# Reordering the ScalarE and VectorE streams of `dn_sample` (convolution, SiLU gating, step rates, output gate)

A Trainium2 kernel in raw Bass, reviewed for correctness before it was run.

## The reference

~~~python
import jax, jax.numpy as jnp
from jax import lax
import numpy as np
D_MODEL = 1024
BATCH = 1
SEQ = 1024
DEPTH = 2
DEC_BATCH = 8
DEC_SEQ = 8
PAST_LEN = 8192
PAGE_SIZE = 128
N_MIXERS = 2
N_ATT_LAYERS = (DEPTH + 1) // 2
N_DN_LAYERS = DEPTH // 2
EPS = 1e-6
N_HEADS = 8
HEAD_DIM = D_MODEL // N_HEADS
N_KV_HEADS = 2
GROUP = N_HEADS // N_KV_HEADS
ATT_WIDTH = N_HEADS * HEAD_DIM
IDX_HEADS = 8
IDX_DIM = 64
TOPK_MAX = 256
Q_BLOCK = 128
ATT_SIZES = (ATT_WIDTH, N_KV_HEADS * HEAD_DIM, N_KV_HEADS * HEAD_DIM, IDX_HEADS * IDX_DIM, IDX_DIM, IDX_HEADS, ATT_WIDTH)
ATT_IN = 2 * ATT_WIDTH + 2 * N_KV_HEADS * HEAD_DIM + IDX_HEADS * IDX_DIM + IDX_DIM + IDX_HEADS
DN_HEADS = 8
DN_DK = 128
DN_DV = 128
DN_WIDTH = DN_HEADS * DN_DV
CONV_W = 4
CONV_DIM = 2 * DN_HEADS * DN_DK + DN_WIDTH
CHUNK = 64
DN_IN = CONV_DIM + DN_WIDTH + 2 * DN_HEADS
kernel_name = 'dsa_gated_deltanet_hybrid_step'
def _rms_norm(x, gain):
    xf = x.astype(jnp.float32)
    y = xf * lax.rsqrt(jnp.mean(xf * xf, axis=-1, keepdims=True) + EPS)
    return (y * gain.astype(jnp.float32)).astype(x.dtype)
def _l2norm(x):
    xf = x.astype(jnp.float32)
    return xf * lax.rsqrt(jnp.sum(xf * xf, axis=-1, keepdims=True) + EPS)
def _split(p, sizes):
    offs, acc = [], 0
    for s in sizes[:-1]:
        acc += s
        offs.append(acc)
    return jnp.split(p, offs, axis=-1)
def _gather_rows(rows, idx):
    return jax.vmap(lambda r, i: r[i])(rows, idx)
def _gated_out(o, gate, w_out):
    return (o * jax.nn.silu(gate)) @ w_out
def _att_project(xn, w_in, q_gain, k_gain, ik_gain):
    B, T, _ = xn.shape
    q, k, v, iq, ik, iw, gate = _split(xn @ w_in, ATT_SIZES)
    q = _rms_norm(q.reshape(B, T, N_HEADS, HEAD_DIM), q_gain) * (HEAD_DIM ** -0.5)
    k = _rms_norm(k.reshape(B, T, N_KV_HEADS, HEAD_DIM), k_gain)
    v = v.reshape(B, T, N_KV_HEADS, HEAD_DIM)
    iq = iq.reshape(B, T, IDX_HEADS, IDX_DIM)
    ik = _rms_norm(ik, ik_gain)
    iw = iw * (IDX_HEADS ** -0.5 * IDX_DIM ** -0.5)
    return q, k, v, iq, ik, iw, gate
def _indexer_topk(iq, iw, ik, q_pos, topk):
    L = ik.shape[1]
    s = jnp.einsum('bthd,bld->bthl', iq.astype(jnp.float32), ik.astype(jnp.float32))
    score = jnp.einsum('bth,bthl->btl', iw.astype(jnp.float32), jax.nn.relu(s))
    admissible = jnp.arange(L)[None, None, :] <= q_pos[None, :, None]
    score = jnp.where(admissible, score, -jnp.inf)
    _, idx = lax.top_k(score, topk)
    return idx, idx <= q_pos[None, :, None]
def _sparse_attend(q, k_sel, v_sel, valid):
    B, T = q.shape[:2]
    qg = q.reshape(B, T, N_KV_HEADS, GROUP, HEAD_DIM).astype(jnp.float32)
    logits = jnp.einsum('btgrd,btkgd->btgrk', qg, k_sel.astype(jnp.float32))
    logits = jnp.where(valid[:, :, None, None, :], logits, -jnp.inf)
    p = jax.nn.softmax(logits, axis=-1)
    o = jnp.einsum('btgrk,btkgd->btgrd', p, v_sel.astype(jnp.float32))
    return o.reshape(B, T, ATT_WIDTH).astype(q.dtype)
def _att_prompt(q, k, v, iq, iw, ik):
    B, S = q.shape[:2]
    nb = S // Q_BLOCK
    topk = min(TOPK_MAX, S // 4)
    def to_blocks(a):
        return jnp.swapaxes(a.reshape(B, nb, Q_BLOCK, *a.shape[2:]), 0, 1)
    def block(args):
        qb, iqb, iwb, pos = args
        idx, valid = _indexer_topk(iqb, iwb, ik, pos, topk)
        return _sparse_attend(qb, _gather_rows(k, idx), _gather_rows(v, idx), valid)
    pos = jnp.arange(S).reshape(nb, Q_BLOCK)
    out = lax.map(block, (to_blocks(q), to_blocks(iq), to_blocks(iw), pos))
    return jnp.swapaxes(out, 0, 1).reshape(B, S, ATT_WIDTH)
def _att_sample(q, k, v, iq, iw, ik, cache_k, cache_v, cache_idx_k, page_table, layer):
    B, T = q.shape[:2]
    past = page_table.shape[1] * PAGE_SIZE
    ik_past = cache_idx_k[page_table][..., layer, :].reshape(B, past, IDX_DIM)
    ik_all = jnp.concatenate([ik_past.astype(ik.dtype), ik], axis=1)
    q_pos = past + jnp.arange(T)
    idx, valid = _indexer_topk(iq, iw, ik_all, q_pos, min(TOPK_MAX, (past + T) // 4))
    in_past = idx < past
    pidx = jnp.minimum(idx, past - 1)
    phys = jax.vmap(lambda pt, pg: pt[pg])(page_table, pidx // PAGE_SIZE)
    off = pidx % PAGE_SIZE
    nidx = jnp.clip(idx - past, 0, T - 1)
    def select(cache, new):
        old = cache[phys, off][:, :, :, layer]
        return jnp.where(in_past[..., None, None], old.astype(new.dtype), _gather_rows(new, nidx))
    return _sparse_attend(q, select(cache_k, k), select(cache_v, v), valid)
def _short_conv(x, buf, w):
    T = x.shape[1]
    xp = jnp.concatenate([buf.astype(x.dtype), x], axis=1)
    y = sum(xp[:, i:i + T] * w[i] for i in range(CONV_W))
    return jax.nn.silu(y), xp[:, T:]
def _gated_delta_chunked(q, k, v, g, beta, S0):
    B, T, H, _ = q.shape
    n = -(-T // CHUNK)
    pad = n * CHUNK - T
    def blocks(a):
        a = jnp.pad(a, [(0, 0), (0, pad)] + [(0, 0)] * (a.ndim - 2))
        return a.reshape(B, n, CHUNK, H, -1).transpose(1, 0, 3, 2, 4)
    qc, kc, vc = blocks(q), blocks(k), blocks(v)
    gc, bc = blocks(g[..., None])[..., 0], blocks(beta[..., None])[..., 0]
    incl = jnp.tril(jnp.ones((CHUNK, CHUNK), bool))
    strict = jnp.tril(jnp.ones((CHUNK, CHUNK), bool), k=-1)
    eye = jnp.eye(CHUNK, dtype=jnp.float32)
    def step(S, inp):
        qb, kb, vb, gb, bb = inp
        gcum = jnp.cumsum(gb, axis=-1)
        diff = gcum[..., :, None] - gcum[..., None, :]
        decay = jnp.exp(jnp.where(incl, diff, -jnp.inf))
        kk = jnp.einsum('bhid,bhjd->bhij', kb, kb)
        a_mat = bb[..., :, None] * kk * jnp.where(strict, decay, 0.0)
        rhs = bb[..., None] * (vb - jnp.exp(gcum)[..., None] * jnp.einsum('bhcd,bhdv->bhcv', kb, S))
        u = lax.linalg.triangular_solve(eye + a_mat, rhs, left_side=True, lower=True, unit_diagonal=True)
        qk = jnp.einsum('bhid,bhjd->bhij', qb, kb) * decay
        o = jnp.exp(gcum)[..., None] * jnp.einsum('bhcd,bhdv->bhcv', qb, S) + jnp.einsum('bhij,bhjv->bhiv', qk, u)
        glast = gcum[..., -1]
        S_new = jnp.exp(glast)[..., None, None] * S + jnp.einsum(
            'bhcd,bhcv->bhdv', kb * jnp.exp(glast[..., None] - gcum)[..., None], u)
        return S_new, o
    S_fin, o = lax.scan(step, S0, (qc, kc, vc, gc, bc))
    o = o.transpose(1, 0, 3, 2, 4).reshape(B, n * CHUNK, H, -1)[:, :T]
    return o, S_fin
def _dn_branch(xn, S0, conv_buf, w_in, conv_w, A_log, dt_bias, o_gain, w_out):
    B, T, _ = xn.shape
    qkv, z, b, a = _split(xn @ w_in, (CONV_DIM, DN_WIDTH, DN_HEADS, DN_HEADS))
    qkv, new_buf = _short_conv(qkv, conv_buf, conv_w)
    q, k, v = _split(qkv, (DN_HEADS * DN_DK, DN_HEADS * DN_DK, DN_WIDTH))
    q = _l2norm(q.reshape(B, T, DN_HEADS, DN_DK)) * (DN_DK ** -0.5)
    k = _l2norm(k.reshape(B, T, DN_HEADS, DN_DK))
    v = v.reshape(B, T, DN_HEADS, DN_DV).astype(jnp.float32)
    beta = jax.nn.sigmoid(b.astype(jnp.float32))
    g = -jnp.exp(A_log.astype(jnp.float32)) * jax.nn.softplus(a.astype(jnp.float32) + dt_bias.astype(jnp.float32))
    o, S_new = _gated_delta_chunked(q, k, v, g, beta, S0.astype(jnp.float32))
    o = _rms_norm(o, o_gain).astype(xn.dtype).reshape(B, T, DN_WIDTH)
    return _gated_out(o, z, w_out), S_new.astype(S0.dtype), new_buf
def setup_inputs(seed: int = 0) -> dict:
    key = jax.random.key(seed)
    ks = jax.random.split(key, 24)
    n_pages = PAST_LEN // PAGE_SIZE
    n_pool = (5 * DEC_BATCH * n_pages) // 4
    def nrm(k, shape, scale=1.0):
        return scale * jax.random.normal(k, shape, jnp.float32)
    page_table = jax.random.permutation(ks[7], n_pool)[: DEC_BATCH * n_pages].reshape(DEC_BATCH, n_pages).astype(jnp.int32)
    dt = jnp.exp(jax.random.uniform(ks[20], (N_DN_LAYERS, DN_HEADS), jnp.float32, np.log(1e-3), np.log(1e-1)))
    return {
        'x_prompt': nrm(ks[0], (BATCH, SEQ, D_MODEL)),
        'x_sample': nrm(ks[1], (DEC_BATCH, DEC_SEQ, D_MODEL)),
        'cache_k': nrm(ks[2], (n_pool, PAGE_SIZE, N_ATT_LAYERS, N_KV_HEADS, HEAD_DIM)),
        'cache_v': nrm(ks[3], (n_pool, PAGE_SIZE, N_ATT_LAYERS, N_KV_HEADS, HEAD_DIM)),
        'cache_idx_k': nrm(ks[4], (n_pool, PAGE_SIZE, N_ATT_LAYERS, IDX_DIM)),
        'state_dn_S': nrm(ks[5], (DEC_BATCH, N_DN_LAYERS, DN_HEADS, DN_DK, DN_DV), 0.1),
        'state_dn_conv': nrm(ks[6], (DEC_BATCH, N_DN_LAYERS, CONV_W - 1, CONV_DIM)),
        'page_table': page_table,
        'att_norm': 1.0 + nrm(ks[8], (N_ATT_LAYERS, D_MODEL), 0.05),
        'att_w_in': nrm(ks[9], (N_ATT_LAYERS, D_MODEL, ATT_IN), D_MODEL ** -0.5),
        'att_q_gain': 1.0 + nrm(ks[10], (N_ATT_LAYERS, HEAD_DIM), 0.05),
        'att_k_gain': 1.0 + nrm(ks[11], (N_ATT_LAYERS, HEAD_DIM), 0.05),
        'att_ik_gain': 1.0 + nrm(ks[12], (N_ATT_LAYERS, IDX_DIM), 0.05),
        'att_w_out': nrm(ks[13], (N_ATT_LAYERS, ATT_WIDTH, D_MODEL), ATT_WIDTH ** -0.5),
        'dn_norm': 1.0 + nrm(ks[14], (N_DN_LAYERS, D_MODEL), 0.05),
        'dn_w_in': nrm(ks[15], (N_DN_LAYERS, D_MODEL, DN_IN), D_MODEL ** -0.5),
        'dn_conv_w': nrm(ks[16], (N_DN_LAYERS, CONV_W, CONV_DIM), CONV_W ** -0.5),
        'dn_A_log': jnp.log(jax.random.uniform(ks[17], (N_DN_LAYERS, DN_HEADS), jnp.float32, 1.0, 16.0)),
        'dn_dt_bias': dt + jnp.log(-jnp.expm1(-dt)),
        'dn_o_gain': 1.0 + nrm(ks[18], (N_DN_LAYERS, DN_DV), 0.05),
        'dn_w_out': nrm(ks[19], (N_DN_LAYERS, DN_WIDTH, D_MODEL), DN_WIDTH ** -0.5),
    }
def reference(x_prompt, x_sample, cache_k, cache_v, cache_idx_k, state_dn_S, state_dn_conv, page_table,
              att_norm, att_w_in, att_q_gain, att_k_gain, att_ik_gain, att_w_out,
              dn_norm, dn_w_in, dn_conv_w, dn_A_log, dn_dt_bias, dn_o_gain, dn_w_out):
    y_p, y_s = x_prompt, x_sample
    kp, vp, ikp, ks_, vs_, iks = [], [], [], [], [], []
    Sp, cp, Ss, cs = [], [], [], []
    for i in range(DEPTH):
        l = i // N_MIXERS
        if i % N_MIXERS == 0:
            xn = _rms_norm(y_p, att_norm[l])
            q, k, v, iq, ik, iw, gate = _att_project(xn, att_w_in[l], att_q_gain[l], att_k_gain[l], att_ik_gain[l])
            y_p = y_p + _gated_out(_att_prompt(q, k, v, iq, iw, ik), gate, att_w_out[l])
            kp.append(k); vp.append(v); ikp.append(ik)
            xn = _rms_norm(y_s, att_norm[l])
            q, k, v, iq, ik, iw, gate = _att_project(xn, att_w_in[l], att_q_gain[l], att_k_gain[l], att_ik_gain[l])
            o = _att_sample(q, k, v, iq, iw, ik, cache_k, cache_v, cache_idx_k, page_table, l)
            y_s = y_s + _gated_out(o, gate, att_w_out[l])
            ks_.append(k); vs_.append(v); iks.append(ik)
        else:
            xn = _rms_norm(y_p, dn_norm[l])
            B = xn.shape[0]
            S0 = jnp.zeros((B, DN_HEADS, DN_DK, DN_DV), xn.dtype)
            buf0 = jnp.zeros((B, CONV_W - 1, CONV_DIM), xn.dtype)
            out, S_new, buf_new = _dn_branch(xn, S0, buf0, dn_w_in[l], dn_conv_w[l], dn_A_log[l], dn_dt_bias[l], dn_o_gain[l], dn_w_out[l])
            y_p = y_p + out
            Sp.append(S_new); cp.append(buf_new)
            xn = _rms_norm(y_s, dn_norm[l])
            out, S_new, buf_new = _dn_branch(xn, state_dn_S[:, l], state_dn_conv[:, l], dn_w_in[l], dn_conv_w[l], dn_A_log[l], dn_dt_bias[l], dn_o_gain[l], dn_w_out[l])
            y_s = y_s + out
            Ss.append(S_new); cs.append(buf_new)
    k_prompt = jnp.stack(kp, axis=2)
    v_prompt = jnp.stack(vp, axis=2)
    idx_k_prompt = jnp.stack(ikp, axis=2)
    k_sample = jnp.stack(ks_, axis=2)
    v_sample = jnp.stack(vs_, axis=2)
    idx_k_sample = jnp.stack(iks, axis=2)
    dn_S_prompt = jnp.stack(Sp, axis=1)
    dn_conv_prompt = jnp.stack(cp, axis=1)
    dn_S_sample = jnp.stack(Ss, axis=1)
    dn_conv_sample = jnp.stack(cs, axis=1)
    return (y_p, y_s, k_prompt, v_prompt, idx_k_prompt, k_sample, v_sample, idx_k_sample,
            dn_S_prompt, dn_conv_prompt, dn_S_sample, dn_conv_sample)
_drawn_inputs = setup_inputs
def setup_inputs(seed=0):
    import zlib
    import numpy as np
    out = dict(_drawn_inputs(seed))
    spreads = {}
    factors = {'att_q_gain': 8.0}
    for name, (base, spread) in spreads.items():
        noise = np.random.default_rng([zlib.crc32(name.encode()), seed]).standard_normal(out[name].shape)
        drawn = base * np.exp(spread * noise) if base else spread * noise
        out[name] = __import__('jax').numpy.asarray(drawn.astype(out[name].dtype))
    for name, factor in factors.items():
        out[name] = (out[name] * factor).astype(out[name].dtype)
    return out
~~~

## The kernel before

This version passed the check below.

Parts that the change does not touch are left out, as marked.

~~~python
from contextlib import ExitStack
import numpy as np
import concourse.bass as bass
from concourse import mybir
F32 = mybir.dt.float32
I32 = mybir.dt.int32
U32 = mybir.dt.uint32
ALU = mybir.AluOpType
ACT = mybir.ActivationFunctionType
AX = mybir.AxisListType
P = 128
DM = 1024
KT = DM // P
SEQ = 1024
NT = SEQ // P + 1
ROWS = NT * P
DB, DS = 8, 8
NS = DB * DS
PAST = 8192
PAGE = 128
NPG = PAST // PAGE
POOLN = 640
H, G, HD = 8, 2, 128
GRP = H // G
IH, ID = 8, 64
TOPK = 256
EPS = 1e-6
NB = SEQ // P
FREE = TOPK // P
KM = [P * i * (i + 1) // 2 for i in range(NB + 1)]
CONV = 3072
CW_TAPS = 4
BIG = 1e30
Q0, K0, V0 = 0, 1024, 1280
IQ0, IK0, IW0, G0 = 1536, 2048, 2112, 2120
ATT_IN = 3144
GROUPS = ((2, 3), (4, 5, 6, 7))
SEARCH = [(group, k) for group in GROUPS for k in range(32 + len(group))]
TOPK_IN = {"index": (0, 3), "index_late": (3, 6), "sample_scores": (6, 40), "heads": (34 + 32, len(SEARCH))}
SIGN_FROM = 40 - 34
NX = 3 * TOPK // 8
NX_P, NX_B = 55, 93
NX_C = 0
WR = 3
KEYS, RPG = 16, 8
SEQ_ORDER = (0, 1, 4, 5, 2, 3, 6, 7)
NGI = PAST // (KEYS * P)
RING = 8
FRONT = {"tri": "c_tri", "blk": "c_blk", "m1c": "c_m1", "m2c": "c_m2", "lev": "c_lev", "bsel": "c_bsel", "i16": "c_i16", "b16": "c_b16"}
# ... lines 50 to 53 left out
def new_sem(nc, env, name):
    s = nc.alloc_semaphore(name=name)
# ... lines 56 to 164 left out
def index_project(nc, env):
    d, keep = env["dram"], env["keep"]
    NTRIO = NT // 3
    XR = 3
    NEW = DS // 2
    with ExitStack() as ctx:
        def sb(name, shape, dt=F32):
            return ctx.enter_context(nc.sbuf_tensor(name, shape, dt))
# ... lines 173 to 197 left out
        tpb = ctx.enter_context(nc.psum_tensor("tp_x", [P, 2, 4, P], F32))
        ikp = ctx.enter_context(nc.psum_tensor("ik_ps", [P, 2, 512], F32))
        kq = ctx.enter_context(nc.psum_tensor("iq_key_score", [P, 4, 512], F32))
# ... lines 201 to 217 left out
        EARLY, LATE = range(FREE, 5), range(5, NB)
        SHARE = first_duo[EARLY.stop] // 4
# ... lines 220 to 534 left out
def sample_scores(nc, env):
    d, keep = env["dram"], env["keep"]
    HALF = PAST // 2
    NEW = DS // 2
    CW = 512
    RB = 4
    with ExitStack() as ctx:
        def sb(name, shape, dt=F32):
            return ctx.enter_context(nc.sbuf_tensor(name, shape, dt))
# ... lines 544 to 549 left out
        tps = ctx.enter_context(nc.psum_tensor("tps", [P, 2, 4, P], F32))
        sps = ctx.enter_context(nc.psum_tensor("sps", [P, 2, 2, CW], F32))
        rps = ctx.enter_context(nc.psum_tensor("rps", [P, 2, CW], F32))
# ... lines 553 to 562 left out
        NSTEP = 2 * NGI * DB
        NPAIR = NSTEP // 2
        CHUNKS = NSTEP // DB
# ... lines 566 to 673 left out
def head_project(nc, env, between):
    d, keep = env["dram"], env["keep"]
    m, NC, ACC = NT, 5, 6
    QK = (H + G) * HD
    with ExitStack() as ctx:
        def sb(name, shape, dt=F32):
            return ctx.enter_context(nc.sbuf_tensor(name, shape, dt))
# ... lines 681 to 698 left out
        tpb = ctx.enter_context(nc.psum_tensor("tpb", [P, 2, 4, P], F32))
        acc = ctx.enter_context(nc.psum_tensor("acc", [P, ACC, 512], F32))
# ... lines 701 to 709 left out
        NST = 4
        def stored(par, times):
            return 16 * (NST * times + (1 if par == 0 else 0))
        DUO = ((0, 1), (2, 2), (3, 4))
# ... lines 714 to 751 left out
        def _(sp):
# ... lines 753 to 775 left out
            def first_block():
                blk, row = keep["first_blk"], slice(P, 2 * P)
                sp.wait_ge(mm_done, at[m - 1, 1] + 1)
                sp.wait_ge(st[1], stored(1, 1))
                sp.dma_start(blk["q"][:, 0, :, :].rearrange("p a b -> p (a b)"), d["qT_d"][row, :]).then_inc(first_q, 16)
                sp.wait_ge(st[0], stored(0, 2))
                sp.dma_start(blk["q"][:, 1, :, :].rearrange("p a b -> p (a b)"), d["qT_d"][2 * P:3 * P, :]).then_inc(second_q, 16)
                sp.dma_start(blk["gate"][:, 0, :], d["gate_d"][row, :]).then_inc(first_gate, 16)
                sp.dma_start(blk["x"][:, 0, :], d["x_all"][row, :]).then_inc(first_x, 16)
            for n in range(m):
                if n == m - 1:
# ... lines 787 to 1031 left out
def prompt_attend(nc, env, between):
    d, keep = env["dram"], env["keep"]
    ident, kT, v_nat, key_mask, wo = (keep[k] for k in ("ident", "kT", "v_nat", "key_mask", "wo"))
    NH = NB * H
    LR = 3
    OG_AT, Y_AT, RES_AT = 3, 4, 5
    SQUARE_AT, NORM_AT = 3, 6
    with ExitStack() as ctx:
        def sb(name, shape, dt=F32):
            return ctx.enter_context(nc.sbuf_tensor(name, shape, dt))
# ... lines 1042 to 1050 left out
        ring = ctx.enter_context(nc.psum_tensor("ring", [P, 2, SEQ], F32))
        tpb = ctx.enter_context(nc.psum_tensor("tp_blk", [P, 2, 4, P], F32))
        ops = ctx.enter_context(nc.psum_tensor("o_blk", [P, 2, 512], F32))
# ... lines 1054 to 1072 left out
        LAST_HALF = 2 * NB - 1
# ... lines 1074 to 1136 left out
        def _(pool):
            link = chain(pool, pch)
            link(pool.memset(mhalf[:], -0.5))
            def gated(k):
                i, u = divmod(k, 2)
                hh = slice(4 * u, 4 * u + 4)
# ... lines 1143 to 1154 left out
            for k in range(LAST_HALF):
                gated(k)
                if k == 2 * SQUARE_AT + 2:
                    rms(0)
# ... lines 1159 to 1345 left out
KR, EARLY_KEYS = 8, 4
# ... lines 1347 to 1357 left out
def dn_inputs(nc, env, between):
    d, keep = env["dram"], env["keep"]
    ident, xT = keep["ident"], keep["xT"]
    XR = 3
    CH = [(CONV, 512), (CONV + 512, 512), (CONV + 1024, 16)]
    with ExitStack() as ctx:
        def sb(name, shape, dt=F32):
            return ctx.enter_context(nc.sbuf_tensor(name, shape, dt))
# ... lines 1366 to 1379 left out
        acc = ctx.enter_context(nc.psum_tensor("acc_dn", [P, 6, 512], F32))
# ... lines 1381 to 1387 left out
        tp_done, tp_evac = sem("dtp_done"), sem("dtp_evac")
        mm_done, th_ok, gz_ok, ba_ok = sem("dmm_done"), sem("dth_ok"), sem("dgz_ok"), sem("dba_ok")
        ba_done, baT_ok, ba_nat = sem("ba_done"), sem("baT_ok"), sem("ba_nat")
        phys_ok, row_t, row_ok = sem("phys_ok"), sem("sel_row_t"), env["row_ok"]
# ... lines 1392 to 1395 left out
        PAIRS, PRODUCTS = NB // 2, 7
# ... lines 1397 to 1403 left out
        def made(p, r):
            return PRODUCTS * (p - 1) + r + 1
        def gated(n):
            return 2 * n + 2 if n < 2 else 4 * (n // 2) + 3 + n % 2
        def bank(p, k):
# ... lines 1409 to 1459 left out
        def _(pool):
# ... lines 1461 to 1467 left out
            def gain(n):
                pool.wait_ge(th_ok, gated(n))
                if n >= 2:
                    pool.wait_ge(st[n % 2], 16 * (n // 2))
# ... lines 1472 to 1487 left out
        def _(pe):
# ... lines 1489 to 1515 left out
            for p in range(1, PAIRS):
                n, free = 2 * p, (th_ok, 4) if p < 3 else (c21_ok, 1)
                pe.wait_ge(sa_ok, p)
                pe.wait_ge(*free)
# ... lines 1520 to 1532 left out
                product(bank(p, 2), S4, b22, False, True)
                pe.wait_ge(th_ok, 4 * p + 1)
                product(bank(p, 0), tokens(n + 1, half2), T4, True, True)
            pe.wait_ge(c21_ok, 2)
# ... lines 1537 to 1557 left out
        def _(act):
# ... lines 1559 to 1569 left out
            def silu(n, c):
                act.wait_ge(mm_done, 2 * n + c + 1)
                act.activation(th[:, n, c * 512:(c + 1) * 512], acc[:, 2 * n + c, :], ACT.Silu).then_inc(th_ok, 1)
            def silu_own(n, c):
                v = th[:, n % 2, c * 512:(c + 1) * 512]
                act.activation(v, v, ACT.Silu).then_inc(th_ok, 1)
            evac(0)
            evac(1)
# ... lines 1578 to 1587 left out
            for p in range(1, PAIRS):
# ... lines 1589 to 1604 left out
                act.wait_ge(gz_ok, n - 1)
                act.activation(th[:, 0, 0:512], bank(p, 0), ACT.Silu).then_inc(th_ok, 1)
                if n + 5 < NB:
                    square(n + 5)
# ... lines 1609 to 1753 left out
def conv_attend(nc, env, between):
# ... lines 1755 to 1759 left out
    NCH = CONV // P
    YR = 3
    VR, TR = 12, 8
    QT = 16
    NQT = NS // QT
    STRIPS = 4
    QUADS = NS // STRIPS
    DIAG = 32 + H
    PROBS, WEIGH, OUT, AHEAD = 4, 4, 3, 4
    NU = NS + QT + WEIGH + OUT
    PAIRS = NCH // 2
    PRODUCTS = 7
    POINTS = 4 + PRODUCTS * (PAIRS - 1)
    FIRST = 3
    LAST = POINTS - 1
    HEADS_AT, MASKS_AT = 1, 5
    GATES_AT = 2
# ... lines 1777 to 1786 left out
    with ExitStack() as ctx:
        def sb(name, shape, dt=F32):
            return ctx.enter_context(nc.sbuf_tensor(name, shape, dt))
# ... lines 1790 to 1835 left out
        acc2 = ctx.enter_context(nc.psum_tensor("acc_ch2", [P, 512], F32))
        bank = (acc[:, 0, :], acc[:, 1, :], acc2[:])
        tpk = ctx.enter_context(nc.psum_tensor("tpk", [P, 2, 512], F32))
        lgp = ctx.enter_context(nc.psum_tensor("lgp", [P, 512], F32))
        lgt = ctx.enter_context(nc.psum_tensor("lgt", [P, 512], F32))
        op = ctx.enter_context(nc.psum_tensor("op", [P, 512], F32))
# ... lines 1842 to 2177 left out
        def _(dve):
            link = chain(dve, dch)
            dve.wait_ge(cw_t, 1)
            link(dve.tensor_scalar(cw[:], lgt[:, 0:4 * NCH], 0.5, None, ALU.mult))
            def conv(c):
                i = c // 2
                if c < 2:
# ... lines 2185 to 2287 left out
            def copy_probs(t):
# ... lines 2289 to 2296 left out
                dve.tensor_copy(pTn[:, t % 2, :], lgt[0:32, 256:256 + P]).then_inc(pt_ok, 1)
            def gated(t):
                dve.wait_ge(ot_done, t + 1)
                for g in range(G):
# ... lines 2301 to 2304 left out
            def attend(k0, k1):
                for j in range(NU):
                    if not k0 <= point_of[j] < k1:
                        continue
                    for t in range(NQT):
# ... lines 2310 to 2316 left out
                        if j == b + WEIGH + QT - 1 + OUT:
                            gated(t)
            def step_sizes():
                link(dve.tensor_tensor(t1[:], ba[:, :, H:], dtb[:].unsqueeze(1).broadcast_to([P, NB, H]), ALU.add))
# ... lines 2321 to 2332 left out
            dve.tensor_tensor(t4[:], t2x, b21, ALU.subtract).then_inc(t_ok, 1)
            conv(0)
            gates()
            sums12(1)
# ... lines 2337 to 2342 left out
            for i in range(1, PAIRS):
                beside(pair_point(i, 0))
                sums34(i)
                conv(2 * i - 1)
                beside(pair_point(i, 1))
                part1(i)
# ... lines 2349 to 2360 left out
                out12(i)
                conv(2 * i)
                beside(pair_point(i, 6))
                out21(i)
            conv(NCH - 1)
            dve.wait_ge(xs_in, 16)
            dve.wait_ge(ys_done, 1)
# ... lines 2368 to 2371 left out
def dn_sample(nc, env):
    d, keep = env["dram"], env["keep"]
    ident, cw = keep["ident"], keep["conv_w"]
    NCH = CONV // P
    SEG = CW_TAPS - 1 + DS
    NB3 = DB * (CW_TAPS - 1)
    CG = 4
    NG = NCH // CG
    NR = CONV // 512
    with ExitStack() as ctx:
        def sb(name, shape, dt=F32):
            return ctx.enter_context(nc.sbuf_tensor(name, shape, dt))
        def sem(name):
            return new_sem(nc, env, "sm_" + name)
        HW = 256
        WS = 3
# ... lines 2388 to 2412 left out
        tps = ctx.enter_context(nc.psum_tensor("tp_s", [P, 512], F32))
        bps = ctx.enter_context(nc.psum_tensor("ba_ps", [P, 512], F32))
        acc = ctx.enter_context(nc.psum_tensor("acc_s", [P, 2, 512], F32))
        cbp = ctx.enter_context(nc.psum_tensor("cb_ps", [P, 2, 512], F32))
# ... lines 2417 to 2421 left out
        ss_ok, rs_ok, tp_done, xT_ok = (sem(s) for s in ("ss_ok", "rs_ok", "tp_done", "xT_ok"))
        z_done, ba_done, th_ok, z_rd, gz_ok, ba_ok = (sem(s) for s in ("z_done", "ba_done", "th_ok", "z_rd", "gz_ok", "ba_ok"))
        cb_done, cb_ok, mm, x_ok, conv_ok, tanh_ok, silu_ok = (sem(s) for s in ("cb_done", "cb_ok", "mm", "x_ok", "conv_ok", "tanh_ok", "silu_ok"))
        row_ok, tr_done, pad_ok = (sem(s) for s in ("row_ok", "tr_done", "pad_ok"))
# ... lines 2426 to 2433 left out
                    sp.wait_ge(mm, u - WS + 1)
                sp.dma_start(w[u % WS], wv[:, :, u * 512:(u + 1) * 512]).then_inc(w_in[u % WS], 16)
            def load_gates(u):
                sp.dma_start(wz[:, 4 * u:4 * u + 4, :], wv[:, 4 * u:4 * u + 4, CONV:CONV + DM]).then_inc(wz_in[u], 16)
            def store_rows(first, end):
                sp.wait_ge(row_ok, end)
                for i in range(CW_TAPS - 1):
                    for h in range(2):
                        t = h * NS + DS - CW_TAPS + 1 + i
                        sp.dma_start(d["newbuf_s"].rearrange("(b i) (n h j) -> i h b n j", b=DB, h=2, j=HW)[i, h, :, first:end, :],
                                     nat[t:(h + 1) * NS:DS, first * HW:end * HW].rearrange("b (n j) -> b n j", j=HW)).then_inc(nb_out, 16)
            sp.dma_start(cb_n[:], d["state_dn_conv"].rearrange("b l i n -> (b l i) n")).then_inc(cb_in, 16)
            load_gates(0)
            sp.dma_start(d["newbuf_p"].rearrange("i (c p) -> (i c) p", p=P), env["new_buf"]).then_inc(env["stores"]["nb_out"], 16)
            sp.dma_start(go[:], d["dn_o_gain"][0:1, :].partition_broadcast(P)).then_inc(once, 16)
            sp.dma_start(al[:], d["dn_A_log"][0:1, :].partition_broadcast(NS)).then_inc(once, 16)
            sp.dma_start(dtb[:], d["dn_dt_bias"][0:1, :].partition_broadcast(NS)).then_inc(once, 16)
            sp.dma_start(w_ba[:], wv[:, :, CONV + DM:CONV + DM + 16]).then_inc(wb_in, 16)
            for u in range(3, NR):
                load(u)
            load_gates(1)
            sp.wait_ge(env["stores"]["nb_out"], 16)
            for u in range(3):
                sp.wait_ge(env["stores"][f"qkv_out{u}"], 16 * NCH // 3)
            sp.dma_start(keep["qkv_t1"][:], d["qkv_d"][:, :, P:2 * P].rearrange("c e t -> e c t")).then_inc(q1_in, 16)
            store_rows(0, NR // 2)
        @block.gpsimd
        def _(pool):
            link = chain(pool, pch)
            link(pool.memset(mhalf[:], -0.5))
            link(pool.memset(th[NS:, :], 0.0))
            link(pool.memset(keep["qkv_t0"][:, :, NS:], 0.0))
            link(pool.memset(beta[NS:, 0, :], 0.0))
            pool.memset(g[NS:, 0, :], 0.0).then_inc(pad_ok, 1)
            pool.wait_ge(ss_ok, 1)
            link(pool.tensor_scalar(ss[:], ss[:], 1.0 / DM, EPS, ALU.mult, ALU.add))
            pool.tensor_tensor(rs[0:NS, :], ss[:], mhalf[:], ALU.pow).then_inc(rs_ok, 1)
            pool.wait_ge(rs_ok, 2)
            pool.tensor_scalar(rsh[:], rs[:], 0.5, None, ALU.mult).then_inc(rs_ok, 1)
            pool.wait_ge(mm, NR - 1)
            link(pool.memset(keep["home"][:], 0.0))
        @block.tensor
        def _(pe):
            for k in range(KT):
                ins = pe.transpose(tps[:, k * NS:(k + 1) * NS], x[0:NS, k * P:(k + 1) * P], ident[0:NS, 0:NS])
            ins.then_inc(tp_done, 1)
            def buffers():
                pe.wait_ge(cb_in, 16)
                for c in range(NCH):
                    ins = pe.transpose(cbp[:, c // 16, (c % 16) * NB3:(c % 16 + 1) * NB3], cb_n[:, c * P:(c + 1) * P], ident[0:NB3, 0:NB3])
                ins.then_inc(cb_done, 1)
            def project(u):
                pe.wait_ge(w_in[u % WS], 16 * (u // WS + 1))
                if u >= 2:
                    pe.wait_ge(row_ok, u - 1)
                for k in range(KT):
                    for h in range(2):
                        ins = pe.matmul(acc[h * NS:(h + 1) * NS, u % 2, 0:HW], xT[:, k, :], w[u % WS][:, k, h * HW:(h + 1) * HW],
                                        start=(k == 0), stop=(k == KT - 1))
                ins.then_inc(mm, 1)
            def turn(u):
                pe.wait_ge(row_ok, u + 1)
                pe.wait_ge(cb_ok, 1)
                if u >= 2:
                    pe.wait_ge(x_ok, u - 1)
                dst = cbp[:, u % 2, 0:256].rearrange("p (h i t) -> p i h t", h=2, i=2)
                for i in range(2):
                    ins = pe.transpose(dst[:, i], nat[:, u * HW + i * P:u * HW + (i + 1) * P], ident[:])
                ins.then_inc(tr_done, 1)
            def steps():
                pe.wait_ge(wb_in, 16)
                for k in range(KT):
                    ins = pe.matmul(bps[0:NS, 0:16], xT[:, k, :], w_ba[:, k, :], start=(k == 0), stop=(k == KT - 1))
                ins.then_inc(z_done, 1)
            def gates():
                for k in range(KT):
                    if k % 4 == 0:
                        pe.wait_ge(wz_in[k // 4], 16)
                    for h in range(2):
                        ins = pe.matmul(yp[h * NS:(h + 1) * NS, 0, :], xT[:, k, :], wz[:, k, h * 512:(h + 1) * 512], start=(k == 0), stop=(k == KT - 1))
                ins.then_inc(z_done, 1)
            pe.wait_ge(xT_ok, 1)
            for u in range(NR):
                project(u)
                if u == 1:
                    buffers()
                if u >= 1:
                    turn(u - 1)
                if u == 3:
                    steps()
            turn(NR - 1)
            gates()
        @block.scalar
        def _(act):
            act.activation(junk, x[0:NS, :], ACT.Square, accum_out=ss[:]).then_inc(ss_ok, 1)
            for name in ("tri", "blk", "m1c", "m2c", "lev"):
                act.dma_start(keep[name][:].rearrange("p a b -> p (a b)"), d[FRONT[name]]).then_inc(front_in, 16)
            for name in ("bsel", "i16", "b16"):
                act.dma_start(keep[name][:], d[FRONT[name]]).then_inc(front_in, 16)
            act.wait_ge(rs_ok, 3)
            def buffers():
                act.wait_ge(cb_done, 1)
                for u in range(2):
                    c0, c1 = 16 * u, min(NCH, 16 * u + 16)
                    ins = act.copy(xp[:, c0:c1, :, 0:3], cbp[:, u, 0:(c1 - c0) * NB3].rearrange("p (c b i) -> p c b i", b=DB, i=3))
                ins.then_inc(cb_ok, 1)
            def row(u):
                act.wait_ge(mm, u + 1)
                act.mul(nat[:, u * HW:(u + 1) * HW], acc[:, u % 2, 0:HW], rs[:]).then_inc(row_ok, 1)
            def columns(n):
                act.wait_ge(tr_done, n + 1)
                act.copy(xp[:, n * CG:(n + 1) * CG, :, 3:], cbp[:, n % 2, 0:CG * NS].rearrange("p (c b t) -> p c b t", b=DB, t=DS)).then_inc(x_ok, 1)
            def squash(n):
                act.wait_ge(conv_ok, n + 1)
                act.activation(thc[:, n * CG:(n + 1) * CG, :], y[:, n * CG:(n + 1) * CG, :], ACT.Tanh).then_inc(tanh_ok, 1)
            row(0)
            row(1)
            buffers()
            columns(0)
            row(2)
            columns(1)
            row(3)
            columns(2)
            act.wait_ge(z_done, 1)
            act.mul(ba[:], bps[0:NS, 0:16], rs[0:NS, :]).then_inc(ba_ok, 1)
            row(4)
            columns(3)
            act.wait_ge(gb, 1)
            act.activation(beta[0:NS, 0, :], ba[:, 0:H], ACT.Exp, scale=-1.0).then_inc(ga, 1)
            act.activation(al[:], al[:], ACT.Exp)
            act.activation(t2[:], t2[:], ACT.Exp, scale=-1.0).then_inc(ach, 1)
            act.wait_ge(ach, 1)
            act.activation(t2[:], t2[:], ACT.Ln, bias=1.0).then_inc(ga, 1)
            row(5)
            columns(4)
            for n in range(3):
                squash(n)
            columns(5)
            for n in range(3, NG):
                squash(n)
            act.wait_ge(z_done, 2)
            act.activation(th2[:], yp[:, 0, :], ACT.Tanh, scale=rsh[:]).then_inc(th_ok, 1)
        @block.vector
        def _(dve):
            link = chain(dve, dch)
            dve.wait_ge(env["stores"]["dg_in"], 16)
            dve.wait_ge(tp_done, 1)
            dve.tensor_tensor(xT[:], tps[:].rearrange("p (k t) -> p k t", k=KT), keep["dn_gain"][:].unsqueeze(2).broadcast_to([P, KT, NS]), ALU.mult).then_inc(xT_ok, 1)
            dve.wait_ge(rs_ok, 1)
            dve.tensor_copy(rs[NS:, :], rs[0:NS, :]).then_inc(rs_ok, 1)
            dve.wait_ge(once, 48)
            dve.wait_ge(rs_ok, 3)
            link(dve.tensor_scalar(go[:], go[:], rsh[:], None, ALU.mult))
            def conv(n):
                dve.wait_ge(x_ok, n + 1)
                dve.wait_ge(cb_ok, 1)
                cs = slice(n * CG, (n + 1) * CG)
                out = y[:, cs, :].rearrange("p c (b t) -> p c b t", b=DB)
                for i in range(4):
                    tap = cw[:, i * NCH + n * CG:i * NCH + (n + 1) * CG].unsqueeze(2).unsqueeze(3).broadcast_to([P, CG, DB, DS])
                    if i == 0:
                        link(dve.tensor_tensor(out, xp[:, cs, :, 0:DS], tap, ALU.mult))
                    else:
                        v = tp[:, i % 2, :, :]
                        link(dve.tensor_tensor(v.rearrange("p c (b t) -> p c b t", b=DB), xp[:, cs, :, i:i + DS], tap, ALU.mult))
                        ins = dve.tensor_tensor(y[:, cs, :], y[:, cs, :], v, ALU.add)
                        if i < 3:
                            link(ins)
                ins.then_inc(conv_ok, 1)
            def gated(n):
                cs = slice(n * CG, (n + 1) * CG)
                dve.wait_ge(tanh_ok, n + 1)
                dve.scalar_tensor_tensor(y[:, cs, :], thc[:, cs, :], 1.0, y[:, cs, :], ALU.add, ALU.mult).then_inc(silu_ok, 1)
            def steps():
                dve.wait_ge(ba_ok, 1)
                link(dve.tensor_tensor(t1[:], ba[:, H:], dtb[:], ALU.add))
                dve.scalar_tensor_tensor(t2[:], t1[:], -1.0, t1[:], ALU.mult, ALU.max).then_inc(gb, 1)
            def rates():
                dve.wait_ge(ga, 1)
                dve.wait_ge(pad_ok, 1)
                b0, g0 = beta[0:NS, 0, :], g[0:NS, 0, :]
                link(dve.tensor_scalar(b0, b0, 1.0, None, ALU.add))
                link(dve.reciprocal(b0, b0))
                dve.wait_ge(ga, 2)
                link(dve.scalar_tensor_tensor(t1[:], t1[:], 0.0, t2[:], ALU.max, ALU.add))
                link(dve.scalar_tensor_tensor(g0, t1[:], -1.0, al[:], ALU.mult, ALU.mult))
            conv(0)
            conv(1)
            conv(2)
            steps()
            conv(3)
            rates()
            conv(4)
            for n in range(3):
                gated(n)
            conv(5)
            for n in range(3, NG):
                gated(n)
            dve.wait_ge(th_ok, 1)
            link(dve.tensor_tensor(zg[:].rearrange("p (h e) -> p h e", e=HD), yp[:, 0, :].rearrange("p (h e) -> p h e", e=HD),
                                   go[:].unsqueeze(1).broadcast_to([P, H // 2, HD]), ALU.mult))
            dve.wait_ge(ss_ok, 1)
            for c in range(2):
                dve.scalar_tensor_tensor(th[0:NS, c * 512:(c + 1) * 512], th2[c * NS:(c + 1) * NS, :], 1.0, zg[c * NS:(c + 1) * NS, :], ALU.add, ALU.mult).then_inc(z_rd, 1)
def dn_scan(nc, env):
    d, keep = env["dram"], env["keep"]
    ident, beta, g = keep["ident"], keep["beta"], keep["g"]
    HG = H // 2
    BS = 16
    with ExitStack() as ctx:
        def sb(name, shape, dt=F32):
            return ctx.enter_context(nc.sbuf_tensor(name, shape, dt))
        def sem(name):
            return new_sem(nc, env, "sc_" + name)
        wo = keep["home"][:].rearrange("p (h n) -> p h n", h=H)
        S = sb("S_p", [P, H, HD])
        Ss = [keep["w_out_s"][:].rearrange("p a (b v) -> p (a b) v", v=HD), keep["S_s"][:]]
        qkv, gz, y = ([keep[f"{k}{i}"] for i in range(2)] for k in ("qkv_t", "gz_t", "y_t"))
        sq = keep["home"][:].rearrange("p (h b m) -> p h b m", h=H, b=DB)
        tri, blk, m1c, m2c, lev, bsel, i16, b16 = (keep[k] for k in FRONT)
        gsel = sb("gsel", [P, DB, H])
        eglS = sb("eglS", [P, DB, H])
        dec = sb("decay", [P, H, P])
        qk = sb("qk_decay", [P, 2, H, P])
        A = dec
        L = sb("L", [P, 2, H, P])
        T = sb("T", [P, H, P])
        flat = T[:].rearrange("p h c -> p (h c)")
        T32, TT32 = (flat[:, 256 * a:256 * a + 256].rearrange("p (h c) -> p h c", c=32) for a in range(2))
        T64 = flat[0:64, 512:].rearrange("p (h c) -> p h c", c=64)
        LN = H * NB
        Bb = sb("blk_in", [LN, 17 * BS])
        Xb = sb("blk_inv", [LN, 17 * BS])
        XbT = sb("blk_inv_t", [LN, BS, BS])
        prod = sb("blk_prod", [LN, 512])
        Mb = sb("blk_mid", [LN, 64])
        pk = sb("blk_packed", [P, 2, H, BS])
        TT = sb("TT", [P, 2, H, P])
        Y = sb("Y", [P, H, P])
        flat = Y[:].rearrange("p h c -> p (h c)")
        Y16, Y32 = (flat[:, 256 * a:256 * a + 256].rearrange("p (h c) -> p h c", c=32) for a in range(2))
        Y64 = flat[0:64, 512:].rearrange("p (h c) -> p h c", c=64)
        bv = sb("beta_v", [P, 2, H, P])
        kd = sb("k_decay", [P, 2, H, P])
        gcl = sb("gcl", [P, 2, NT, H])
        ngc = sb("ngc", [P, NT, H])
        ex = sb("exps", [P, 3, NT, H])
        nbe = sb("nbe", [P, 2, H])
        rhs = sb("rhs", [P, H, HD])
        qs = sb("qS_s", [P, H, HD])
        u = sb("u", [P, H, HD])
        o = sb("o_t", [P, H, HD])
        sqo = rhs
        sso = sb("ss_o", [P, H])
        rso = sb("rs_o", [P, H])
        mhalf = sb("mhalf_o", [P, H])
        ogT = sb("ogT_dn", [P, H, P])
        mgc = sb("minus_gc", [P, NT, H])
        ssk = sb("ss_qk", [P, 2, 2 * H])
        rqk = sb("r_qk", [P, 2, 2 * H])
        br = sb("beta_r", [P, 2, H])
        brr = sb("beta_rr", [P, 2, H])
        rq = sb("r_q", [P, 2, H])
        rqq = sb("r_qq", [P, 2, H])
        kdm = [sb("k_masked", [P, H, P]), sb("k_masked2", [P, H, P])]
        pair = sb("pair_of_sequence", [P, DB // 2])
        PA = ctx.enter_context(nc.psum_tensor("PA", [P, 4, 512], F32))
        PB = ctx.enter_context(nc.psum_tensor("PB", [P, 3, 512], F32))
        PY = ctx.enter_context(nc.psum_tensor("PY", [P, 512], F32))
        wo_in, qs_ok, half_ok = sem("wo_in"), sem("qs_ok"), sem("half_ok")
        front_in, q1_in, gy1_in, ss_in = (env["stores"][k] for k in ("front_in", "q1_in", "gy1_in", "ss_in"))
        in_ = [sem("in0"), sem("in1")]
        gz_in, y_in = [sem("gz_in0"), sem("gz_in1")], [sem("y_in0"), sem("y_in1")]
        fa, fb = sem("PA_filled"), sem("PB_filled")
        a_dve, a_act = sem("PA_read_dve"), sem("PA_read_act")
        b_dve, b_act = sem("PB_read_dve"), sem("PB_read_act")
        fy, y_dve = sem("PY_filled"), sem("PY_read")
        gvec_ok, ex_ok, ed_ok, L_ok, T1_ok = (sem(s) for s in ("gvec_ok", "ex_ok", "ed_ok", "L_ok", "T1_ok"))
        rn_ok, kd_ok, kraw_ok, sqk_ok = sem("rn_ok"), sem("kd_ok"), sem("kraw_ok"), sem("sqk_ok")
        dec_ok, eq_ok, rk_ok = sem("dec_ok"), sem("eq_ok"), sem("rk_ok")
        blk_out, blk_in, inv_ok, TT_ok, T_ok, diag_ok = (sem(s) for s in ("blk_out", "blk_in", "inv_ok", "TT_ok", "T_ok", "diag_ok"))
        inv_out, pk_in = [sem("inv_out0"), sem("inv_out1")], [sem("pk_in0"), sem("pk_in1")]
        sq_ok, ssr_ok, rso_ok, og_ok, kdm_ok, gsel_ok, s_zero, pair_ok = (
            sem(s) for s in ("sq_ok", "ssr_ok", "rso_ok", "og_ok", "kdm_ok", "gsel_ok", "s_zero", "pair_ok"))
        spread_ok = sem("spread_ok")
        st = [env["stores"][f"y2_out{u}"] for u in range(2)]
        s_out = env["stores"]["s_out"]
        dch, pch = sem("dve_chain"), sem("pool_chain")
        STEPS = (1, 2)
        EARLY = 6
        PAIRS = DB // 2
        def lnum(n, l):
            return l if n == 0 else n + 2
        def lslot(n, l):
            return l % 2 if n == 0 else 1
        def us(n):
            return L[:, 0] if n == 0 else u
        def share(n):
            return range(0, 4) if n == 0 else range(n + 3, n + 4) if n <= 4 else range(0)
        def group(q):
            return q // 2, q % 2
        def strip(b):
            return slice(32 * b, 32 * b + 32)
        def inverse_done(n, r):
            return ra.turn[("dTT", 0, STEPS[-1], r) if n == 0 else ("dTT", n, 6)]
        ua, ub = [], []
        for n in range(NT):
            if n == 0:
                ua += [((what, n, r), a_dve) for what in ("kt", "qt") for r in range(2)]
                ua += [(("gc", n), a_dve), (("gs", n), a_act)]
            ua += [((what, n, r), a_dve) for what in ("R", "kk", "qk") for r in range(2)]
            ua += [(("vt", n, r), a_act) for r in range(2)]
            if n >= 2:
                ua += [(("qt", n, r), a_dve) for r in range(2)]
            if n == 0:
                ua += [(("L1", n, r), a_dve) for r in range(2)]
                ua += [((what, 1, r), a_dve) for what in ("kt", "qt") for r in range(2)]
            if n == 0:
                for l in STEPS:
                    ua += [(("Y", n, l, r), a_act) for r in range(2)]
                    for r in range(2):
                        ua.append((("dTT", n, l, r), a_dve))
                        if l < STEPS[-1]:
                            ua.append((("dT", n, l, r), a_dve))
            else:
                for l in (4, 5):
                    ua += [(("Y", n, l), a_act), (("dTT", n, l), a_dve), (("dT", n, l), a_dve)]
# ... lines 2761 to 2798 left out
        STORED = ((), (0,), (4, 1), (5,), (2, 6), (3,), (7,), (), ())
        FIRST = [(what, r) for what in ("kt", "qt") for r in range(2)]
# ... lines 2801 to 3453 left out
        def _(dve):
# ... lines 3455 to 3529 left out
            def base(n):
                def pairs(t, s, row, col):
                    v = t[:].rearrange("l (p r) -> l p r", r=34 * s)
                    return v[:, :, BS * row + col:BS * row + col + BS * s].rearrange("l p (i c) -> l p i c", c=BS)[:, :, :, 0:s]
                dve.wait_ge(blk_in, 16 * n)
                link(dve.tensor_copy(Xb[:, 0:BS * BS], i16[:]))
# ... lines 3536 to 3591 left out
            def norm(n):
# ... lines 3593 to 3595 left out
                dve.tensor_reduce(sso[:], sqo[:], AX.X, ALU.add).then_inc(ssr_ok, 1)
            def gated(n, r):
                p = n % 2
                if r == 0:
# ... lines 3600 to 3629 left out
            def tail(n, more):
# ... lines 3631 to 3634 left out
                if not more:
                    norm(n)
                    output(n - 1, 1)
                    gated(n, 0)
                    gated(n, 1)
                    states(n, 0)
                    states(n, 1)
# ... lines 3642 to 3648 left out
                sampled_states(share(n)[3:] if n == 0 else share(n))
                gated(n, 0)
                join32(m)
                gated(n, 1)
                if n >= 1:
                    output(n - 1, 1)
# ... lines 3655 to 3665 left out
def constants():
# ... lines 3667 to 3694 left out
    c["c_i16"] = np.tile(np.eye(16).reshape(1, 256), (NS, 1))
# ... lines 3696 to 3698 left out
def build(nc, d):
    with ExitStack() as ctx:
        def sb(name, shape, dt=F32, c=ctx):
            return c.enter_context(nc.sbuf_tensor(name, shape, dt))
        keep = {"ident": sb("ident", [P, P]), "beta": sb("beta", [P, NT, H]), "g": sb("g", [P, NT, H])}
        stores = {k: ctx.enter_context(nc.semaphore(k)) for k in (
# ... lines 3705 to 3708 left out
        for name, shape, dt in (("top_v", [P, TOPK], F32), ("top_i", [P, TOPK], U32), ("og_s", [P, H, NS], F32), ("kT_new", [P, G, NS], F32),
                                ("xnT", [P, KT, NS + SEQ], F32)):
            keep[name] = late.enter_context(nc.sbuf_tensor(name, shape, dt, side="right"))
        keep["xT"] = keep["xnT"][:, :, NS:]
        late_rows = ctx.enter_context(ExitStack())
        keep["scores"] = late_rows.enter_context(nc.sbuf_tensor("scores", [P, PAST // 2 + DS // 2], F32, side="right"))
        with ExitStack() as att:
# ... lines 3716 to 3723 left out
            with ExitStack() as index:
# ... lines 3725 to 3729 left out
                keep["w_kvq"] = early.enter_context(nc.sbuf_tensor("w_kvq", [P, KT, 1024], F32, side="right"))
# ... lines 3731 to 3739 left out
            for name, shape in (("dn_ahead", [P, 3, DM]), ("w_z0", [P, KT, 512]), ("dn_ss", [P, 2, 1]), ("dn_rs", [P, 2, 1])):
                keep[name] = ahead_rows.enter_context(nc.sbuf_tensor(name, shape, F32, side="right"))
# ... lines 3742 to 3748 left out
        for name, shape in (("w_out_s", [P, H, 512]), ("home", [P, H * DM]), ("y_t0", [P, DM]), ("conv_w", [P, 4 * CONV // P]), ("dn_gain", [P, KT]), ("S_s", [P, DB // 2 * H, HD])):
            keep[name] = sampled.enter_context(nc.sbuf_tensor(name, shape, F32))
# ... lines 3751 to 3755 left out
        keep["acc_ch"] = ch_psum.enter_context(nc.psum_tensor("acc_ch", [P, 2, 512], F32))
# ... lines 3757 to 3773 left out
def kernel(**inputs):
# ... lines 3775 to 3788 left out
    for name, v in ins.items():
        arrays[f"in_{name}"] = v
        d[name] = nc.dram_tensor(f"in_{name}", v.shape, mybir.dt.from_np(v.dtype), kind="ExternalInput").ap()
# ... lines 3792 to 3796 left out
    for name, shape in scratch.items():
        d[name] = nc.dram_tensor(name, shape, F32, kind="Internal").ap()
    for name, shape in outs.items():
        d[name] = nc.dram_tensor(f"out_{name}", shape, F32, kind="ExternalOutput").ap()
# ... lines 3801 to 3809 left out
~~~

## The change

The change shortens the sampled DeltaNet front end by interleaving work that used to run in batches. ScalarE computes the step-rate exponentials earlier and spreads the `squash` calls between the remaining `row` and `columns` calls. VectorE runs `steps` after two convolutions, gates each group soon after its tanh is ready, and puts `rates` after the last convolution. The gate product `zg` now starts as soon as the gate projection is finished, alongside ScalarE's tanh of the same projection, and only the final combination waits for that tanh.

~~~diff
--- before.py
+++ after.py
@@ -2555,23 +2555,24 @@
             row(3)
             columns(2)
             act.wait_ge(z_done, 1)
             act.mul(ba[:], bps[0:NS, 0:16], rs[0:NS, :]).then_inc(ba_ok, 1)
-            row(4)
-            columns(3)
             act.wait_ge(gb, 1)
             act.activation(beta[0:NS, 0, :], ba[:, 0:H], ACT.Exp, scale=-1.0).then_inc(ga, 1)
             act.activation(al[:], al[:], ACT.Exp)
             act.activation(t2[:], t2[:], ACT.Exp, scale=-1.0).then_inc(ach, 1)
             act.wait_ge(ach, 1)
             act.activation(t2[:], t2[:], ACT.Ln, bias=1.0).then_inc(ga, 1)
+            row(4)
+            columns(3)
+            for n in range(3):
+                squash(n)
             row(5)
             columns(4)
-            for n in range(3):
-                squash(n)
+            squash(3)
             columns(5)
-            for n in range(3, NG):
-                squash(n)
+            squash(4)
+            squash(5)
             act.wait_ge(z_done, 2)
             act.activation(th2[:], yp[:, 0, :], ACT.Tanh, scale=rsh[:]).then_inc(th_ok, 1)
         @block.vector
         def _(dve):
@@ -2618,21 +2619,23 @@
                 link(dve.scalar_tensor_tensor(t1[:], t1[:], 0.0, t2[:], ALU.max, ALU.add))
                 link(dve.scalar_tensor_tensor(g0, t1[:], -1.0, al[:], ALU.mult, ALU.mult))
             conv(0)
             conv(1)
+            steps()
             conv(2)
-            steps()
             conv(3)
-            rates()
-            conv(4)
             for n in range(3):
                 gated(n)
+            conv(4)
+            gated(3)
             conv(5)
-            for n in range(3, NG):
-                gated(n)
-            dve.wait_ge(th_ok, 1)
+            rates()
+            gated(4)
+            dve.wait_ge(z_done, 2)
             link(dve.tensor_tensor(zg[:].rearrange("p (h e) -> p h e", e=HD), yp[:, 0, :].rearrange("p (h e) -> p h e", e=HD),
                                    go[:].unsqueeze(1).broadcast_to([P, H // 2, HD]), ALU.mult))
+            gated(5)
+            dve.wait_ge(th_ok, 1)
             dve.wait_ge(ss_ok, 1)
             for c in range(2):
                 dve.scalar_tensor_tensor(th[0:NS, c * 512:(c + 1) * 512], th2[c * NS:(c + 1) * NS, :], 1.0, zg[c * NS:(c + 1) * NS, :], ALU.add, ALU.mult).then_inc(z_rd, 1)
 def dn_scan(nc, env):
~~~

## The check

The check is the build for the chip, then a run in the instruction-level simulator with its race detector on. The run must end, and the outputs must be finite and agree with the reference within bounds. The ways it can end:

A. it passes
B. a data race: two accesses to the same memory (SBUF, PSUM or DRAM) that nothing orders, a PSUM bank conflict among them
C. a semaphore race: a wait that different increments can meet, or an increment or clear that is not ordered with a wait and can change what the wait sees
D. deadlock or hang: instructions wait on each other for ever, whether the build finds the cycle, the simulator stops, or the run times out
E. NaN or inf turns up in an output or on the way
F. wrong values: finite, but they differ from the reference by more than the check allows
G. a read of memory that was never written or still holds another tile's data, or an access out of bounds
H. the build refuses the kernel: no space, an operand or instruction that the hardware rules do not allow, or a check of the builder such as low-precision accumulation
I. the chip stops the program with an error

## The review, before the run

**Deadlock over the new order.** ScalarE reaches `act.wait_ge(gb, 1)` after `columns(2)`, so `x_ok` is 3. VectorE needs only `x_ok` 2 for `conv(0)` and `conv(1)`, then `ba_ok` 1 in `steps()`. `ba_ok` is raised just before the `gb` wait, so that pair closes.

- PE needs nothing from the rate block. `project(4)` wants `row_ok` 3, and `turn(3)` wants `row_ok` 4 and `x_ok` 2.
- `squash(0..2)` need `conv_ok` 3, which `conv(2)` gives with `x_ok` 3. `gated(0..2)` follow with `tanh_ok` 3.
- `row(5)` needs `mm` 6, and `project(5)` needs `row_ok` 4. `columns(4)` needs `turn(4)`, which wants `row_ok` 5 and `x_ok` 3.
- `squash(3)` needs `conv(3)`, which wants `x_ok` 4. `columns(5)` needs `turn(5)`, which wants `row_ok` 6 and `x_ok` 4.
- `squash(4)` needs `conv(4)`, which sits behind `gated(2)` and wants `x_ok` 5.
- `squash(5)` needs `conv(5)`, which sits behind `gated(3)` (`tanh_ok` 4, already given) and wants `x_ok` 6. There is no cycle.

**Semaphore counts.** `conv_ok`, `tanh_ok`, `silu_ok`, `x_ok` and `row_ok` each keep one incrementing engine and rising order. `z_done` is raised twice, both times by PE in order, so `z_done` 2 means `gates()` is finished.

**Step rates.** `t2` passes from VectorE to ScalarE through `gb` and back through `ga` 2. `beta` is guarded by `ga` 1 and `pad_ok`. `t1` is linked and nothing between `steps()` and `rates()` writes it. `al` is loaded before `gb`, because VectorE waits `once` 48 first. Safe.

**Convolution buffers.** `tp` is reused in program order with links, as before. `gated(n)` rewrites only its own slice of `y`, after ScalarE has read it (`tanh_ok`). `columns(n)` and `conv(n)` use the same `xp` slice, ordered by `x_ok`.

**PSUM banks of the ring.** `acc[:, u % 2]` is guarded by `row_ok` u−1 and `cbp[:, u % 2]` by `x_ok` u−1. Both are unchanged.

**The gate bank, `yp[:, 0, :]`.** This place deserves the least trust. PE writes the bank in `gates()`. ScalarE reads all of it: `act.wait_ge(z_done, 2)`, then `act.activation(th2[:], yp[:, 0, :], ACT.Tanh, ...)`. VectorE also reads all of it in the `zg` product.

Before the change, `dve.wait_ge(th_ok, 1)` stood in front of the `zg` product, so VectorE read only after ScalarE's read had completed. Now the product has only `dve.wait_ge(z_done, 2)` in front of it, and the `th_ok` wait comes after `gated(5)`.

Nothing else orders the two reads. The last link from ScalarE to VectorE before `zg` is `tanh_ok` 5, from `squash(4)`, which is ahead of the `th2` activation. No signal from `zg` reaches ScalarE before `th2`.

The overlap is likely in practice. `gates()` is 16 fp32 matmuls of 512 columns after the last `turn`, so both engines may well be parked on the same `z_done` value and start together. Both cover 128 partitions by 512 columns of one 2 KiB bank, hence every quadrant.

The Trainium skill's "PSUM — Partial Sum Buffer" page counts this as a collision: two engines in one bank and quadrant at once, two reads included, with wrong data for the readers. A detector that treats bank conflicts as races should report the ScalarE/VectorE pair. A byte-level detector that ignores read against read would let it through, which is the main route to a pass.

**Aliases.** The definitions of `thc`, `zg` and `th2` are not shown. `squash(0)` now runs before `row(5)`, so it may precede the end of `project(5)`. If `thc` shared space with the last weight slot, that would also be a race.

**Values.** The arithmetic is unchanged. `zg` uses `go` already scaled by `rsh`, and the final loop still waits `th_ok` and the linked `zg`.

Chances: A 31, B 60, C 2, D 2, E 1, F 1, G 1, H 1, I 1.

Forecast: B

## The result

The version failed with a data race.

~~~text
PsumBankConflict: PSUM bank conflict (core 0): DVE READ(acc_ch) and the earlier Activation READ(acc_ch) both use PSUM bank 0, partitions 0-31, and nothing orders them: the earlier instruction is Activation instruction #967 and engine DVE is only synchronized with Activation instructions through #965. Two engines may not access one 2048-byte PSUM bank within the same 32-partition quadrant at the same time, reads included and whether or not their bytes overlap (here partitions 0-127 on Activation and 0-127 on DVE): the bank is one single-ported RAM per partition and the hardware does not arbitrate. On trn2 the NEFF runs to completion and NRT reports TRAINIUM_NC_ERROR_TYPE_PSUM_COLLISION (NRT_EXEC_COMPLETED_WITH_ERR, code 1004), a colliding read can return corrupted data and a colliding Activation or DVE write is mostly dropped; measured for every pairing of a PE write, an Activation read or write and a DVE read or write in one block, clean across quadrants and across banks. Order the two with a semaphore wait, or put them on different banks. (neuron-cc's scheduler fences such pairs, in a pass concourse does not run; Tile serializes the accesses to each PSUM bank.)
Prior Instruction I-10962 : ACT Activation wait:S[sm_z_done]>=2 out=[dt.float32@tanh_pair_set:[[512, 128], [1, 512]]] in=[dt.float32@acc_ch_set:[[1024, 128], [1, 512]], 0, dt.float32@rs_half_s_set:[[1, 128], [1, 1]], 0] func=ActivationFunctionType.Tanh  update:S[sm_th_ok]++1
Current Instruction I-11090 : DVE TensorTensor wait:S[sm_z_done]>=2 out=[dt.float32@z_gain_set:[[512, 128], [1, 512]]] in=[dt.float32@acc_ch_set:[[1024, 128], [1, 512]], dt.float32@gain_o_s_set:[[128, 128], [0, 4], [1, 128]]] op=AluOpType.mult  update:S[sm_dve_chain]++1
~~~

## The repair

A later version passed the same check. Against the failing version:

~~~diff
--- before.py
+++ after.py
@@ -2624,23 +2624,22 @@
             conv(2)
             conv(3)
             for n in range(3):
                 gated(n)
             conv(4)
             gated(3)
             conv(5)
             rates()
             gated(4)
-            dve.wait_ge(z_done, 2)
+            gated(5)
+            dve.wait_ge(th_ok, 1)
             link(dve.tensor_tensor(zg[:].rearrange("p (h e) -> p h e", e=HD), yp[:, 0, :].rearrange("p (h e) -> p h e", e=HD),
                                    go[:].unsqueeze(1).broadcast_to([P, H // 2, HD]), ALU.mult))
-            gated(5)
-            dve.wait_ge(th_ok, 1)
             dve.wait_ge(ss_ok, 1)
             for c in range(2):
                 dve.scalar_tensor_tensor(th[0:NS, c * 512:(c + 1) * 512], th2[c * NS:(c + 1) * NS, :], 1.0, zg[c * NS:(c + 1) * NS, :], ALU.add, ALU.mult).then_inc(z_rd, 1)
 def dn_scan(nc, env):
     d, keep = env["dram"], env["keep"]
     ident, beta, g = keep["ident"], keep["beta"], keep["g"]
     HG = H // 2
     BS = 16
     with ExitStack() as ctx:
~~~

## Why

**The fault.** `gates()` on PE writes `yp[:, 0, :]` and raises `z_done` to 2. Two engines then read that region:

- ScalarE: `act.wait_ge(z_done, 2)`, then `act.activation(th2[:], yp[:, 0, :], ACT.Tanh, scale=rsh[:])`.
- VectorE, after the change: `dve.wait_ge(z_done, 2)`, then the `tensor_tensor` that multiplies `yp[:, 0, :]` by `go` into `zg`.

`z_done` orders PE before each reader. It says nothing about one reader against the other. The version before had `dve.wait_ge(th_ok, 1)` in front of the product, and `th_ok` is raised by the tanh itself. The change moved that wait behind the product.

**How the message comes about.** The tool reports the two instructions with the same wait, `wait:S[sm_z_done]>=2`. Both PSUM inputs are `acc_ch_set:[[1024, 128], [1, 512]]`: 128 partitions by 512 fp32, which is 2048 bytes per partition and so a whole bank. All four quadrants are shared, and the message names partitions 0-31.

It adds that DVE is synchronized with Activation only through #965, while the tanh is #967. ScalarE's stream ends `squash(4)`, `squash(5)`, tanh. VectorE's last wait on ScalarE before the product is in `gated(4)`, `dve.wait_ge(tanh_ok, n + 1)` with n = 4, and `squash(4)` satisfies it. That is two instructions before the tanh if the waits are carried by the instructions, as the printed ones are. The numbers fit.

**The repair.** The line that cures it is `dve.wait_ge(th_ok, 1)`, put back in front of the product. `th_ok` is updated by the activation, so VectorE reads the bank only after ScalarE's read is complete. This orders the accesses and does not merely silence the check.

Dropping `dve.wait_ge(z_done, 2)` loses nothing. The tanh waited for `z_done` 2, so `th_ok` implies that the matmuls are done.

Moving `gated(5)` in front of the product does not cure the race. Its wait on `tanh_ok` 6 would extend the order only to `squash(5)`, one instruction short of the tanh. Keeping `gated(5)` after the product, with the `th_ok` wait before it, should also pass; not run.

The rest of the reordering stays in the version that passed: the earlier exponentials and spread `squash` calls on ScalarE, and the moved `steps()`, `rates()` and `gated(0..4)` on VectorE. None of it is part of this fault.

**Not settled.** The message reports a missing order, not an observed overlap, so it does not show whether the two reads met in simulated time. Reading the projection from two different banks, or making the tanh wait for the product instead, would also answer the message; neither was run. No timing is shown, so what the overlap would have saved is unknown.

## On a chip

Yes, if the two reads overlap, which is likely if both engines are already waiting when `z_done` reaches 2. The Trainium skill's "PSUM — Partial Sum Buffer" page and the tool message both say the hardware does not arbitrate: the run ends with status 1004 and a colliding read can return wrong data, ScalarE read against VectorE read included. No chip run of this kernel is shown.

## The review in hindsight

The forecast was right, and the review named the place. The deciding step was to ask what orders the two readers of `yp[:, 0, :]` against each other, not only each against the writer. It found that "The last link from ScalarE to VectorE before `zg` is `tanh_ok` 5, from `squash(4)`, which is ahead of the `th2` activation." The message's #965 against #967 fits that count.

One flaw is the 31 left for a pass, resting on "A byte-level detector that ignores read against read would let it through". The choice offered under B already counted a PSUM bank conflict among the races, and the old code held both reads apart with `th_ok`, so that hedge was too large.

The side suspicion about where `thc` lives did not come true: the repaired version keeps `squash(0)` ahead of `row(5)` and passes.

## What to carry to other kernels

When a wait is moved or exchanged for an earlier one, list everything the old wait ordered. A wait on a consumer's semaphore such as `th_ok` may also be the only thing that keeps two readers of one PSUM bank apart.

In PSUM, check every pair of engines that touch a bank and quadrant, reads against reads included. A semaphore from the common producer orders neither reader against the other, and it can start both together.
